# A change to a kernel

A Trainium2 kernel in Tile for eight cores. Each change is traced through the code before it is run; then its result is given, and at the end why.

## The inputs

From the reference program:

~~~python
D_MODEL = 1024
BATCH = 1
SEQ = 512
DEPTH = 2
D_MIX = D_MODEL
W_GROUP = D_MIX // 4
HEAD_DIM = 64
ROT_DIM = HEAD_DIM // 4
ROPE_THETA = 500000.0
Q_BLOCK = 128
EPS = 1e-6
DSA_HEADS = W_GROUP // HEAD_DIM
IDX_HEADS = 8
IDX_DIM = 32
IDX_ROT = IDX_DIM // 4
DSA_TOPK = 256
NSA_HEADS = W_GROUP // HEAD_DIM
CMP_LEN = 32
CMP_STRIDE = 16
SLC_BLOCK = 64
SLC_TOPN = 16
WINDOW = 512
CONV_WIDTH = 3
POOL_GROUPS = 4
POOL_WINDOWS = (2, 4, 8, 16)
POOL_CH = W_GROUP // POOL_GROUPS
D_IN = sum(w for _, w in IN_SPLITS)
kernel_name = "hybrid_parallel_dsa_nsa_conv_pool"
take_rows = jax.vmap(lambda a, i: a[i])
_drawn_inputs = setup_float32
def setup_float32(seed: int = 0) -> dict:
    key = jax.random.key(0)
    ks = jax.random.split(key, 11)
    f32 = jnp.float32
    x = jax.random.normal(ks[0], (BATCH, SEQ, D_MODEL), f32)
    norm_w = 1.0 + 0.1 * jax.random.normal(ks[1], (DEPTH, D_MODEL), f32)
    w_in = jax.random.normal(ks[2], (DEPTH, D_MODEL, D_IN), f32) * D_MODEL ** -0.5
    w_out = jax.random.normal(ks[3], (DEPTH, D_MIX, D_MODEL), f32) * D_MIX ** -0.5
    conv_w = jax.random.normal(ks[4], (DEPTH, CONV_WIDTH, W_GROUP), f32) * CONV_WIDTH ** -0.5
    pe_cmp = 0.02 * jax.random.normal(ks[5], (DEPTH, CMP_LEN, HEAD_DIM), f32)
    w_cmp_k = jax.random.normal(ks[6], (DEPTH, CMP_LEN * HEAD_DIM, HEAD_DIM), f32) * (CMP_LEN * HEAD_DIM) ** -0.5
    w_cmp_v = jax.random.normal(ks[7], (DEPTH, CMP_LEN * HEAD_DIM, HEAD_DIM), f32) * (CMP_LEN * HEAD_DIM) ** -0.5
    pool_w = jax.random.normal(ks[8], (DEPTH, POOL_GROUPS, POOL_CH, POOL_CH), f32) * POOL_CH ** -0.5
    pool_scale = 1.0 + 0.1 * jax.random.normal(ks[9], (DEPTH, W_GROUP), f32)
    final_norm_w = 1.0 + 0.1 * jax.random.normal(ks[10], (D_MODEL,), f32)
    return {"x": x, "norm_w": norm_w, "w_in": w_in, "w_out": w_out, "conv_w": conv_w,
            "pe_cmp": pe_cmp, "w_cmp_k": w_cmp_k, "w_cmp_v": w_cmp_v, "pool_w": pool_w,
            "pool_scale": pool_scale, "final_norm_w": final_norm_w}
def setup_float32(seed=0):
    import zlib
    import numpy as np
    out = dict(_drawn_inputs(seed))
    spreads = {}
    factors = {'pe_cmp': 8.0}
    for name, (base, spread) in spreads.items():
        noise = np.random.default_rng([zlib.crc32(name.encode()), seed]).standard_normal(out[name].shape)
        drawn = base * np.exp(spread * noise) if base else spread * noise
        out[name] = __import__('jax').numpy.asarray(drawn.astype(out[name].dtype))
    for name, factor in factors.items():
        out[name] = (out[name] * factor).astype(out[name].dtype)
    return out
def setup_inputs():
    return {k: jnp.asarray(v).astype(jnp.bfloat16) for k, v in setup_float32(0).items()}
~~~

## The kernel

This version passes the check below. Parts that the changes do not touch are left out, as marked.

~~~python
import ml_dtypes
import numpy as np
import concourse.bass as bass
from concourse import mybir
BF = mybir.dt.bfloat16
F32 = mybir.dt.float32
ALU = mybir.AluOpType
ACT = mybir.ActivationFunctionType
AX = mybir.AxisListType
GROUPS = [list(range(8))]
NEG = -1e30
EPS = 1e-6
L, D, T = 2, 1024, 512
CMP_N = 31
WINS = (2, 4, 8, 16)
NOSYNC = mybir.DependencyInfo(mybir.DependencyClass.NoSync, mybir.DependencyReason.DATA)
SYNC = mybir.DependencyInfo(mybir.DependencyClass.Sync, mybir.DependencyReason.DATA)
def input_shard_spec():
    return {}
BCOL, FCOL = {}, {}
def _layout(cols, widths):
    off = 0
# ... lines 23 to 27 left out
NB = NB0 + _layout({}, [])
# ... lines 29 to 33 left out
NB = _off
NF = _layout(FCOL, [("cs", 48), ("ccos", 32), ("csin", 32), ("winv", 4), ("swap", 128), ("corr", 128), ("pair", 128)])
def _tables():
    q, j = np.meshgrid(np.arange(4), np.arange(16), indexing="ij")
    f32 = np.zeros((8, 128, NF), np.float32)
    b16 = np.zeros((8, 128, NB), np.float32)
# ... lines 40 to 47 left out
    def put(tab, cols, c, name, off, val, rows=slice(None)):
        a = cols[name][0] + off
        tab[c, rows, a : a + val.shape[-1]] = val
    for c in range(8):
# ... lines 52 to 62 left out
        for ch in range(2):
# ... lines 64 to 80 left out
        for tl in range(2):
# ... lines 82 to 84 left out
            put(b16, BCOL, c, "cmpm", 32 * tl, np.tile(np.where(ok, 0, NEG), (4, 1)))
# ... lines 86 to 92 left out
    return f32, b16.astype(ml_dtypes.bfloat16)
def bc(ap, axis, n):
    v = ap.unsqueeze(axis)
    shape = list(v.shape)
    shape[axis] = n
    return v.to_broadcast(shape)
class Planner:
    def __init__(self):
        self.events, self.now, self.held, self.freed = {}, 0.0, set(), {}
    def mark(self, name):
        self.events[name] = self.now
    def unlock(self, name):
        self.held.remove(name)
        self.freed[name] = self.now
    def run(self, streams):
        free = {}
        live = [[0.0, rank, g, next(g, None)] for rank, g in enumerate(streams)]
        while True:
            best = None
            for st in live:
                want = st[3]
                if want is None:
                    continue
                if want[0] == "on":
                    if want[1] not in self.events:
                        continue
                    start = max(st[0], self.events[want[1]])
                elif want[0] == "at":
                    start = max(st[0], want[1])
                elif want[0] == "lock":
                    if want[1] in self.held:
                        continue
                    start = max(st[0], self.freed.get(want[1], 0.0))
                else:
                    start = max(st[0], free.get(want[0], 0.0))
                if best is None or (start, st[1]) < best[0]:
                    best = ((start, st[1]), st)
            if best is None:
                assert all(st[3] is None for st in live), [st[3] for st in live]
                return
            (start, _), st = best
            want = st[3]
            if want[0] in ("on", "at", "lock"):
                st[0] = start
                if want[0] == "lock":
                    self.held.add(want[1])
            else:
                free[want[0]] = start + want[1]
                st[0] = start + want[1] + 0.15
            self.now = st[0]
            st[3] = next(st[2], None)
def kernel(tc, ins, outs):
    nc = tc.nc
    out = outs[0]
    pid = nc.partition_id()
    tf, tb16 = _tables()
    f32_dram = nc.inline_tensor(tf)
# ... lines 150 to 154 left out
    ):
        def S(shape, dt, name, tag=None, bufs=1):
            return sb.tile(shape, dt, name=name, tag=tag or name.split("_")[0], bufs=bufs)
        def P(shape, dt, name, tag, bufs):
            return ps.tile(shape, dt, name=name, tag=tag, bufs=bufs)
        V, A, G, M = nc.vector, nc.scalar, nc.gpsimd, nc.tensor
        dma = nc.sync.dma_start
# ... lines 162 to 166 left out
        def after(d, *on):
            for o in on:
                tc.add_manual_dep(d.ins, o.ins.name, SYNC, reason="paced load")
        def behind(i, *on):
            for o in on:
                tc.add_manual_dep(i.ins, o.ins.name, NOSYNC, reason="issue order")
            return i
        xr = S([64, D], BF, "xr")
        xv = ins["x"].rearrange("b (q c j) d -> q (b c) j d", q=4, c=8)
        b16 = S([128, NB], BF, "b16")
        vrow = S([16, 128], BF, "vrow")
        wv = [ins["w_in"][l].rearrange("(k p) n -> p k n", p=128) for l in range(L)]
        wi_, wo, pw = [], [], []
        wc = S([128, 32, 128], BF, "wc")
        G.memset(wc[:], 0.0)
        for l in range(L):
            wi_.append(S([128, 8, 3380], BF, f"win{l}"))
            wo.append(S([128, 8, 1024], BF, f"wo{l}"))
            pw.append(S([128, 2, 128], BF, f"pw{l}"))
        vrow2 = S([16, 128], BF, "vrow2")
        perow = S([64, 128], BF, "perow")
        pev = ins["pe_cmp"].rearrange("l p d -> (l p) d")
        dma(out=b16[:, 0:NB0], in_=b16a_dram[:, :])
        dma(out=vrow[:], in_=ins["norm_w"].rearrange("l (k p) -> (l k) p", p=128))
        dma(out=wi_[0][:, 0:4, 256:680], in_=wv[0][:, 0:4, 256:680])
        for q in range(4):
            (nc.sync, nc.scalar)[q % 2].dma_start(out=xr[16 * q : 16 * q + 16, :], in_=xv[q, bass.ds(pid, 1)].rearrange("o j d -> (o j) d"))
        A.dma_start(out=vrow2[0:12, :], in_=ins["conv_w"].rearrange("l j (c p) -> (l j c) p", p=128))
        A.dma_start(out=vrow2[12:16, :], in_=ins["pool_scale"].rearrange("l (c p) -> (l c) p", p=128))
        A.dma_start(out=perow[:, 0:64], in_=pev)
        A.dma_start(out=perow[:, 64:128], in_=pev)
        for l in range(L):
            G.memset(pw[l][:], 0.0)
            for hf in range(2):
                A.dma_start(out=pw[l][64 * hf : 64 * hf + 64, :, 64 * hf : 64 * hf + 64],
                            in_=ins["pool_w"][l, hf::2].rearrange("g c d -> c g d"))
        bulk = []
        def load(dst, src, *on):
            d = dma(out=dst, in_=src)
            if len(bulk) >= 3:
                after(d, bulk[-3])
                behind(d, bulk[-1])
            after(d, *on)
            bulk.append(d)
        def load_w(l, a, b, *on):
            st = 4 if b - a > 300 else 8
            for k in range(0, 8, st):
                load(wi_[l][:, k : k + st, a:b], wv[l][:, k : k + st, a:b], *on)
        load(wi_[0][:, 4:8, 256:680], wv[0][:, 4:8, 256:680])
        dma(out=b16[:, NB0:NB], in_=b16b_dram[bass.ds(pid, 1)].rearrange("o p f -> (o p) f"))
        f32 = S([128, NF], F32, "f32")
        dma(out=f32[:], in_=f32_dram[bass.ds(pid, 1)].rearrange("o p f -> (o p) f"))
        load_w(0, 1192, 1588)
        load_w(0, 0, 256)
        load_w(0, 936, 1192)
        load_w(0, 680, 936)
        def B(name, off=0, n=None):
            a, b = BCOL[name]
            return b16[:, a + off : (b if n is None else a + off + n)]
        def F(name, off=0, n=None):
            a, b = FCOL[name]
            return f32[:, a + off : (b if n is None else a + off + n)]
        ident, ones = B("ident"), B("ones")
        E = {(0, 0): B("E", 0, 128), (1, 0): B("E", 128, 128), (1, 1): B("E", 256, 128)}
        cml = B("cml")
        vps = P([128, 16], BF, "vps", "tp", 1)
        M.transpose(vps[:], vrow[:], ident[0:16, 0:16])
        nwT = S([128, 16], F32, "nwT")
        V.tensor_copy(nwT[:], vps[:])
        xps = P([128, 8, 64], BF, "xps", "xo", 1)
        for k in range(8):
            M.transpose(xps[:, k, :], xr[:, 128 * k : 128 * k + 128], ident[0:64, 0:64])
        xsrc = xps[:]
        vec = S([128, 16], F32, "vec")
        peT = S([128, 64], BF, "peT")
        cdg, pwf, pwu = {}, {}, {}
        def early_tables():
            vps2 = P([128, 16], BF, "vps2", "big", 1)
            M.transpose(vps2[:], vrow2[:], ident[0:16, 0:16])
            V.tensor_copy(vec[:], vps2[:])
            for l in range(L):
                cdg[l] = S([128, 6, 128], BF, f"cdg{l}")
                pwf[l] = S([128, 2, 128], BF, f"pwf{l}")
                pwu[l] = S([128, 2, 128], BF, f"pwu{l}")
                for i in range(6):
                    V.tensor_scalar(out=cdg[l][:, i, :], in0=ident, scalar1=vec[:, 6 * l + i : 6 * l + i + 1], scalar2=None, op0=ALU.mult)
        def pool_tables():
            pps = P([128, 64], BF, "pps", "big", 1)
            M.transpose(pps[:], perow[:], ident[0:64, 0:64])
            V.tensor_copy(peT[:], pps[:])
            for l in range(L):
                for ch in range(2):
                    V.tensor_scalar(out=pwf[l][:, ch, :], in0=pw[l][:, ch, :], scalar1=F("winv", 2 * ch, 1), scalar2=None, op0=ALU.mult)
                    V.tensor_scalar(out=pwu[l][:, ch, :], in0=pw[l][:, ch, :], scalar1=F("winv", 2 * ch + 1, 1), scalar2=None, op0=ALU.mult)
        def rope(dst, src, c2, s2, H, half, rows, name, parts=None, eng=None):
            eng = eng or V
            m1 = S([rows, H, 2 * half], F32, f"m1{name}")
            m2 = S([rows, H, 2, half], F32, f"m2{name}")
            eng.tensor_tensor(out=m1[:], in0=src, in1=bc(c2, 1, H), op=ALU.mult)
            for i in range(2):
                eng.tensor_tensor(out=m2[:, :, i, :], in0=src[:, :, half * (1 - i) : half * (1 - i) + half],
                                in1=bc(s2[:, half * i : half * i + half], 1, H), op=ALU.mult)
            m2v = m2[:].rearrange("p h a d -> p h (a d)")
            for d, lo, hi in parts or ((dst, 0, H),):
                i = eng.tensor_tensor(out=d, in0=m1[:, lo:hi], in1=m2v[:, lo:hi], op=ALU.add)
            return i
        def gather(dst, src, pat, tag, **kw):
            with tc.collective(replica_groups=GROUPS, shared_outs=[dst], sems=1, stream=tag) as cc:
                cc.remote_dma_broadcast_einops(dst, src, remote_sem=cc.sems[0], repeat=pat, **kw)
                cc.wait_inc(cc.sems[0], 16, acquire=[dst])
# ... lines 277 to 282 left out
        for l in range(L):
# ... lines 284 to 292 left out
            if l == 0:
                early_tables()
            def proj(t, off, lo, hi, start, stop):
                for k in range(8):
                    M.matmul(t[:, off : off + hi - lo], lhsT=xw[:, k, :], rhs=w[:, k, lo:hi],
                             start=start and k == 0, stop=stop and k == 7)
            ms = P([64, 1], F32, n_("ms"), "tp", 1)
            for k in range(8):
                M.matmul(ms[:], lhsT=sq[:, k, :], rhs=ones[:, 0:1], start=k == 0, stop=k == 7)
            p0 = P([64, 512], F32, n_("p0"), "mm", 2)
            proj(p0, 0, 320, 680, True, True)
            lnr = S([64, 1], F32, n_("lnr"))
            r = S([64, 1], F32, n_("r"))
            A.activation(out=lnr[:], in_=ms[:], func=ACT.Ln, bias=epsc[0:64])
            A.activation(out=r[:], in_=lnr[:], func=ACT.Exp, scale=-0.5)
            r8 = S([64, 2], F32, n_("r8"))
            A.activation(out=r8[:, 0:1], in_=r[:], func=ACT.Copy, scale=0.125)
            A.activation(out=r8[:, 1:2], in_=r[:], func=ACT.Copy, scale=-1.0)
            rb = S([128, 64], F32, n_("rb"))
            hT = S([128, 8, 64], BF, n_("hT"))
            csr = S([64, 48], F32, n_("csr"))
            V.tensor_scalar(out=csr[:], in0=F("cs")[0:64], scalar1=r[:], scalar2=None, op0=ALU.mult)
            csq = S([64, 32], F32, n_("csq"))
            G.tensor_scalar(out=csq[:], in0=csr[:, 0:32], scalar1=0.125, scalar2=None, op0=ALU.mult)
            def rcopy(dst, src, s=None):
                A.activation(out=dst, in_=src, func=ACT.Copy, scale=r[:] if s is None else s)
            p1 = P([64, 512], F32, n_("p1"), "mm", 2)
            def proj1(ks):
                for k in ks:
                    for off, lo, hi in ((0, 1192, 1576), (384, 256, 320), (448, 1576, 1588)):
                        M.matmul(p1[:, off : off + hi - lo], lhsT=xw[:, k, :], rhs=w[:, k, lo:hi],
                                 start=k == 0 and off == 0, stop=k == 7 and off == 448)
            itok = S([64, 9, 32], BF, n_("itok"))
            idx9 = p0[:, 64:352].rearrange("p (h d) -> p h d", d=32)
# ... lines 327 to 337 left out
            X = S([64, 8, 16], BF, n_("X"))
            V.scalar_tensor_tensor(out=X[:], in0=bc(p0[:, 352:360], 2, 16), scalar=r[:], in1=bc(B("eq16")[0:64], 1, 8),
                                   op0=ALU.mult, op1=ALU.mult)
            qips = P([32, 8, 64], BF, n_("qips"), "big", 1)
            for h in range(8):
                M.transpose(qips[:, h, :], itok[:, h, :], ident[0:64, 0:64])
            qiT = S([32, 4, 8, 16], BF, n_("qiT"))
            V.tensor_copy(qiT[:], qips[:].rearrange("p h (q r) -> p q h r", q=4))
            msb = P([128, 64], F32, n_("msb"), "big", 1)
            for k in range(8):
                M.matmul(msb[:], lhsT=ones, rhs=sq[:, k, :], start=k == 0, stop=k == 7)
            proj1(range(3, 8))
            A.activation(out=rb[:], in_=msb[:], func=ACT.Ln, bias=epsc[:])
            A.activation(out=rb[:], in_=rb[:], func=ACT.Exp, scale=-0.5)
            wps = P([128, 4], F32, n_("wps"), "tp", 1)
            M.matmul(wps[:], lhsT=X[:].rearrange("p h r -> p (h r)"), rhs=B("ind")[0:64], start=True, stop=True)
            wcol = S([128, 4], F32, n_("wcol"))
            V.tensor_copy(wcol[:], wps[:])
            wsel = S([128, 4, 32], BF, n_("wsel"))
            for q in (3, 2, 1):
                G.tensor_scalar(out=wsel[:, q, :], in0=B("et", 32 * (q % 2), 32), scalar1=wcol[:, q : q + 1], scalar2=None, op0=ALU.mult)
            if l == 0:
                pool_tables()
            scw = P([128, 256], F32, n_("scw"), "oT", 1)
            scp = scw[:]
            for ln in range(0, 128, 32):
                M.matmul(scp[ln : ln + 32, :], lhsT=ident[:, ln : ln + 32], rhs=cml, start=True, stop=ln == 64,
                         tile_position=(0, ln))
            ktok = S([64, 384], BF, n_("ktok"))
            G.memset(ktok[:, 192:256], 0.0)
            k3 = p1[:, 128:512].rearrange("p (h d) -> p h d", d=128)
            kt3 = ktok[:, 0:192].rearrange("p (h d) -> p h d", d=64)
            rcopy(kt3[:, :, 16:64], k3[:, :, 16:64])
            rope(kt3[:, :, 0:16], k3[:, :, 0:16], csr[:, 0:16], csr[:, 16:32], 3, 8, 64, n_("k"))
            rcopy(ktok[:, 256:384], p1[:, 0:128])
            rcopy(vtok[:, 64:192].rearrange("p (s d) -> p s d", d=64), k3[:, 0:2, 64:128])
            gcl = S([64, 12], F32, n_("gcl"))
            V.tensor_scalar(out=gcl[:], in0=p1[:, 448:460], scalar1=r8[:, 1:2], scalar2=80.0, op0=ALU.mult, op1=ALU.min)
            p2 = P([64, 512], F32, n_("p2"), "mm", 2)
            kps = P([128, 3, 64], BF, n_("kps"), "big", 1)
            for s in range(3):
                M.transpose(kps[:, s, :], ktok[:, 128 * s : 128 * s + 128], ident[0:64, 0:64])
            kmine = S([128, 192], BF, n_("kmine"))
            V.tensor_copy(kmine[:], kps[:].rearrange("p s t -> p (s t)"))
            kall = S([128, 8, 192], BF, n_("kall"))
            vall = S([128, 4, 192], BF, n_("vall"))
            gather(kall[:], kmine[:], "R p f -> S p R f", "k")
            gather(vall[:], vtok[:], "R (q j) f -> S (R j) q f", "v", sizes={"q": 4})
            proj(p2, 256, 936, 1192, True, True)
            q8 = p2[:].rearrange("p (h d) -> p h d", d=64)
            qa = S([64, 4, 64], BF, n_("qa"))
            qb = S([64, 4, 2, 64], BF, n_("qb"))
            rcopy(qb[:, :, 0, 16:64], q8[:, 4:8, 16:64], r8[:, 0:1])
            rope(qb[:, :, 0, 0:16], q8[:, 4:8, 0:16], csq[:, 0:16], csq[:, 16:32], 4, 8, 64, n_("q"))
            G.tensor_copy(qb[:, :, 1, :], qb[:, :, 0, :])
            V.tensor_tensor(out=hT[:], in0=xw[:], in1=bc(rb[:], 1, 8), op=ALU.mult)
            def keysT(lo, hi, s, nq):
                return kall[lo:hi, :, 64 * s : 64 * s + 64].rearrange("p r (q j) -> p q r j", j=16)[:, 0:nq]
            kiq = kiall[:].rearrange("p r (q j) -> p q r j", j=16)
            lgs = {}
            for q in (3, 2, 1):
                nk = 128 * (q + 1)
                lgs[q] = P([128, 512], F32, n_(f"lg{q}"), "mm" if q == 1 else "S", 2)
                M.matmul(lgs[q][:, 0:nk], lhsT=qiT[:, q].rearrange("p h r -> p (h r)"), rhs=kiq[:, 0 : q + 1], start=True, stop=True)
            for q in (3, 2, 1):
                nk = 128 * (q + 1)
                rl = S([128, 512], BF, n_(f"rl{q}"), "rl", 2)
                if q != 2:
                    A.activation(out=rl[:, 0:nk], in_=lgs[q][:, 0:nk], func=ACT.Relu)
                else:
                    V.tensor_scalar(out=rl[:, 0:nk], in0=lgs[q][:, 0:nk], scalar1=0.0, scalar2=None, op0=ALU.max)
                for half in range(2 if q > 1 else 1):
                    ln = 64 * half + 32 * (q // 2)
                    n = min(nk - 256 * half, 256)
                    M.matmul(scp[ln : ln + 32, 0:n], lhsT=wsel[:, q, :], rhs=rl[:, 256 * half : 256 * half + n],
                             start=False, stop=q == 1 or q == 2, tile_position=(0, ln))
            sc = S([128, 256], F32, n_("sc"))
            A.copy(sc[:], scp)
            load_w(l, 1588, 1844, kie)
            for a in (1844, 2868, 2356):
                load_w(l, a, a + 512)
            load(wc[0:64, :, 0:64], ins["w_cmp_k"][l].rearrange("(p d) e -> d p e", d=64))
            load(wc[64:128, :, 64:128], ins["w_cmp_v"][l].rearrange("(p d) e -> d p e", d=64))
            for a in (4, 6, 2, 0):
                load(wo[l][:, a : a + 2], ins["w_out"][l, 128 * a : 128 * a + 256].rearrange("(k p) n -> p k n", p=128))
            if l == 0:
                load_w(1, 256, 680)
                load_w(1, 1192, 1588)
                load_w(1, 0, 256)
                load_w(1, 936, 1192)
                load_w(1, 680, 936)
            if last:
                fnw2 = S([128, 512], BF, "fnw2")
                for h in range(2):
                    dma(out=fnw2[64 * h : 64 * h + 64, :],
                        in_=ins["final_norm_w"][512 * h : 512 * h + 512].unsqueeze(0).to_broadcast([64, 512]))
            plan = Planner()
            mark, unlock = plan.mark, plan.unlock
            at = dict(cd=7.0, wc=10.0, wo=16.0)
            selb = S([128, 256], BF, n_("selb"))
            def th_sel():
                srt = S([128, 128], F32, n_("srt"))
                wk = [S([128, 256], F32, n_("wk0")), S([128, 256], F32, n_("wk1"))]
                cur = scw
                for i in range(16):
                    yield "D", 0.335
                    V.max(out=srt[:, 8 * i : 8 * i + 8], in_=cur[:])
                    if i < 15:
                        yield "D", 0.335
                        V.match_replace(out=wk[i % 2][:], in_to_replace=srt[:, 8 * i : 8 * i + 8], in_values=cur[:], imm_value=-3e38)
                        cur = wk[i % 2]
                    if i == 0:
                        mark("scw")
                yield "lock", "big"
                yield "PE", 0.45
                swp = P([128, 128], F32, n_("swp"), "big", 1)
                M.matmul(swp[:], lhsT=F("swap"), rhs=srt[:], start=True, stop=True)
                mg = S([128, 128], F32, n_("mg"))
                thr = S([128, 1], F32, n_("thr"))
                yield "D", 0.2
                V.tensor_tensor(out=mg[:], in0=srt[:], in1=swp[:, ::-1], op=ALU.max)
                unlock("big")
                yield "D", 0.2
                V.tensor_reduce(out=thr[:], in_=mg[:], axis=AX.X, op=ALU.min)
                yield "D", 0.26
                V.tensor_scalar(out=selb[:], in0=sc[:], scalar1=thr[:], scalar2=NEG, op0=ALU.is_lt, op1=ALU.mult)
                mark("selb")
            qaT = S([64, 2, 4, 32], BF, n_("qaT"))
            qbT = S([128, 2, 4, 32], BF, n_("qbT"))
            gcol = S([128, 2, 3], F32, n_("gcol"))
            def th_q():
                yield "lock", "tp"
                yield "PE", 0.2
                qps = P([128, 4, 64], BF, n_("qpsb"), "tp", 1)
                for h in range(4):
                    M.transpose(qps[:, h, :], qb[:, h].rearrange("p a d -> p (a d)"), ident[0:64, 0:64])
                yield "A", 0.26
                A.copy(qbT[:], qps[:].rearrange("p h (t r) -> p t h r", t=2))
                mark("qb")
                unlock("tp")
                gsg = S([64, 12], BF, n_("gsg"))
                ge = S([64, 12], F32, n_("ge"))
                yield "A", 0.3
                sigmoid_tail(gsg[:], ge[:], gcl[:])
                yield "lock", "tp"
                yield "PE", 0.1
                gps = P([128, 2, 3], F32, n_("gps"), "tp", 1)
                for t in range(2):
                    for h in range(4):
                        M.matmul(gps[32 * h : 32 * h + 32, t, :], lhsT=ident[0:64, 32 * t : 32 * t + 32],
                                 rhs=gsg[:, 3 * h : 3 * h + 3], start=True, stop=True)
                yield "A", 0.06
                A.copy(gcol[:], gps[:])
                unlock("tp")
                yield "PE", 1.0
                proj(p2, 0, 0, 256, True, True)
                yield "A", 0.3
                rcopy(qa[:, :, 16:64], q8[:, 0:4, 16:64], r8[:, 0:1])
                yield "D", 0.6
                rope(qa[:, :, 0:16], q8[:, 0:4, 0:16], csq[:, 0:16], csq[:, 16:32], 4, 8, 64, n_("qx"))
                yield "lock", "tp"
                yield "PE", 0.2
                qps = P([128, 4, 64], BF, n_("qpsa"), "tp", 1)
                for h in range(4):
                    M.transpose(qps[0:64, h, :], qa[:, h, :], ident[0:64, 0:64])
                yield "A", 0.26
                A.copy(qaT[:], qps[0:64].rearrange("p h (t r) -> p t h r", t=2))
                mark("qa")
                unlock("tp")
            kcT = S([64, 32], BF, n_("kcT"))
            vct = S([32, 64], BF, n_("vct"))
            def th_cmp():
                yield "at", at["wc"]
                yield "lock", "tp"
# ... lines 512 to 547 left out
            def projT(dst, i, c0, n):
                for k in range(8):
                    M.matmul(dst[:, i, :], lhsT=w[:, k, c0 : c0 + 128], rhs=hT[:, k, :], start=i == 0 and k == 0, stop=i == n - 1 and k == 7)
# ... lines 551 to 553 left out
            def th_gates():
                for part, cols in ((0, [1588, 1716, 680, 808]), (1, [2612, 2740, 3124, 3252])):
                    if part:
                        yield "at", at["cd"]
                    yield "lock", "big"
                    pg = P([128, 4, 64], F32, n_(f"pg{part}"), "big", 1)
                    for i, c0 in enumerate(cols):
                        yield "PE", 0.35
                        projT(pg, i, c0, 4)
                    s4 = slice(4 * part, 4 * part + 4)
                    yield "A", 0.26
                    A.copy(gx[:, s4], pg[:])
                    yield "A", 0.3
                    A.activation(out=gt[:, s4], in_=pg[:], func=ACT.Relu, bias=c80[:])
                    unlock("big")
                    yield "A", 0.3
                    A.activation(out=gt[:, s4], in_=gt[:, s4], func=ACT.Exp, scale=-1.0, bias=c80[:])
                    yield "A", 0.3
                    A.activation(out=gt[:, s4], in_=gt[:, s4], func=ACT.Ln, bias=1.0)
                    yield "A", 0.3
                    A.activation(out=gt[:, s4], in_=gt[:, s4], func=ACT.Exp, scale=-1.0)
                    yield "P", 0.6
                    G.tensor_tensor(out=sg[:, s4], in0=gt[:, s4], in1=gx[:, s4], op=ALU.mult)
                    mark("sg%d" % part)
            mixC = S([128, 2, 64], BF, n_("mixC"))
            mixD = S([128, 2, 64], BF, n_("mixD"))
            def th_cd():
                yield "at", at["cd"]
                yield "lock", "big"
                pc = P([128, 8, 64], F32, n_("pc"), "big", 1)
                for i, c0 in enumerate([2100, 2228, 2356, 2484, 2868, 2996, 1844, 1972]):
                    yield "PE", 0.35
                    projT(pc, i, c0, 8)
                ccx = S([128, 8, 64], F32, n_("ccx"), "xres")
                yield "A", 0.48
                A.copy(ccx[:], pc[:])
                unlock("big")
                umine = S([128, 4, 4, 16], BF, n_("umine"))
                uv = umine[:].rearrange("p q s j -> p s q j")
# ... lines 593 to 632 left out
                for ch in range(2):
                    yield "D", 0.13
                    V.scalar_tensor_tensor(out=mixD[:, ch, :], in0=t2[:, ch, :], scalar=vec[:, 12 + 2 * l + ch : 13 + 2 * l + ch],
                                           in1=sg[:, 6 + ch, :], op0=ALU.mult, op1=ALU.mult)
                mark("cd")
                unlock("tp")
            def causal(t, mr):
                return [(256 * h, 256, E[(t, h)], mr) for h in range(t + 1)]
            def branch(nm, t, lhsT, rhs, nk, masks, gate, v, acc, floor=False, late=None):
                sp = P([128, 512], F32, n_(f"sp{nm}"), "S", 2)
                yield "PE", 0.3 + 1.1 * nk / 512
                M.matmul(sp[:, 0:nk], lhsT=lhsT, rhs=rhs, start=True, stop=False)
                for i, (off, wid, ml, mr) in enumerate(masks):
                    M.matmul(sp[:, off : off + wid], lhsT=ml, rhs=mr, start=False, stop=late is None and i == len(masks) - 1)
                if late:
                    yield "on", "selb"
                    yield "PE", 0.3
                    for i, (off, wid, ml, mr) in enumerate(late):
                        M.matmul(sp[:, off : off + wid], lhsT=ml, rhs=mr, start=False, stop=i == len(late) - 1)
                nb = S([128, 1], F32, n_(f"nb{nm}"))
                yield "D", 0.07 + 0.53 * nk / 512
                V.tensor_reduce(out=nb[:], in_=sp[:, 0:nk], axis=AX.X, op=ALU.max, negate=True)
                if floor:
                    yield "P", 0.17
                    G.tensor_scalar(out=nb[:], in0=nb[:], scalar1=-NEG / 10, scalar2=None, op0=ALU.min)
                pr = S([128, nk], BF, n_(f"pr{nm}"), "pr", 2)
                sm = S([128, 1], F32, n_(f"sm{nm}"))
                yield "A", 0.25 + 0.41 * nk / 512
                A.activation(out=pr[:], in_=sp[:, 0:nk], func=ACT.Exp, bias=nb[:], accum_out=sm[:])
                rc = S([128, 1], F32, n_(f"rc{nm}"))
                yield "D", 0.07
                if floor:
                    V.tensor_scalar(out=sm[:], in0=sm[:], scalar1=1e-30, scalar2=None, op0=ALU.max)
                V.reciprocal(rc[:], sm[:])
                dg = S([128, 128], BF, n_(f"dg{nm}"), "dg", 3)
                if late:
                    yield "D", 0.16
                    V.tensor_scalar(out=dg[:], in0=ident, scalar1=rc[:], scalar2=None, op0=ALU.mult)
                else:
                    yield "P", 0.42
                    G.tensor_scalar(out=dg[:], in0=ident, scalar1=rc[:], scalar2=gate, op0=ALU.mult, op1=ALU.mult)
                nch = max(nk // 128, 1)
                kw = min(nk, 128)
                pt = P([128, 4, 128], F32, n_(f"pt{nm}"), "mm", 2)
                yield "PE", 0.1 * nch
                for c in range(nch):
                    M.matmul(pt[0:kw, c, :], lhsT=pr[:, kw * c : kw * c + kw], rhs=dg[:], start=True, stop=True)
                pb = S([128, 4, 128], BF, n_(f"pb{nm}"), "pb", 2)
                if late and nch == 4:
                    yield "A", 0.26
                    A.copy(pb[:, 0:2, :], pt[:, 0:2, :])
                    V.tensor_copy(pb[:, 2:4, :], pt[:, 2:4, :])
                else:
                    yield "A", 0.05 + 0.42 * nch / 4
                    A.copy(pb[0:kw, 0:nch, :], pt[0:kw, 0:nch, :])
                if late:
                    yield "on", "mixB"
                    if accA[0] is None:
                        accA[0] = P([128, 2, 64], F32, n_("oA"), "oT", 1)
                yield "PE", 0.1 * nch
                for c in range(nch):
                    pv = pb[0:kw, c, :].rearrange("k (a b r) -> k a b r", a=2, b=2)
                    acc[1] += 1
                    for par in range(2):
                        M.matmul(acc[0][64 * par : 64 * par + 64, :, 32 * t : 32 * t + 32], lhsT=v(c), rhs=pv[:, :, par, :],
                                 start=acc[1] == 1, stop=acc[1] == acc[2])
                if acc[1] == acc[2]:
                    mark(acc[3])
# ... lines 701 to 710 left out
            dsa = lambda t: branch(f"a{t}", t, qaT[:, t], keysT(0, 64, 1, 2 * t + 2), 256 * (t + 1), causal(t, cml), None,
                                   lambda c: vall[:, c, 0:64], accA, late=causal(t, selb[:]))
            def th_lane(first, t):
                yield "on", "scw"
                yield "on", "qb"
                if accB[0] is None:
                    accB[0] = P([128, 2, 64], F32, n_("oB"), "oT", 1)
                yield from first(0)
                yield from first(1)
                yield "on", "kc"
                yield from cmp(t)
                yield "on", "qa"
                yield from dsa(t)
            def th_mixB():
                yield "on", "oB"
                yield "on", "sg0"
                yield "D", 0.2
                V.tensor_tensor(out=mixB[:], in0=accB[0][:], in1=sg[:, 0:2], op=ALU.mult)
                mark("mixB")
# ... lines 730 to 733 left out
            def oproj(c, mix, fin):
                if last:
                    for h in range(2):
                        M.matmul(xob[0][64 * h : 64 * h + 64, :], lhsT=mix, rhs=wo[l][:, c, 512 * h : 512 * h + 512],
                                 start=False, stop=fin, tile_position=(0, 64 * h))
                else:
                    for d in range(8):
                        M.matmul(xob[0][:, 64 * d : 64 * d + 64], lhsT=wo[l][:, c, 128 * d : 128 * d + 128], rhs=mix,
                                 start=False, stop=fin and d == 7)
            def th_out():
                yield "A", 0.5
                A.copy(xhi[:], xsf)
                if last:
                    xres = S([128, 512], F32, n_("xres"))
                    yield "A", 0.5
                    A.copy(xres[:], xsf)
                    yield "P", 1.1
                    G.tensor_tensor(out=xlo[:], in0=xres[:], in1=xhi[:], op=ALU.subtract)
                xob[0] = P([128, 512], F32, n_("xo"), "xo", 1)
                yield "PE", 0.6
                if last:
                    for i, part in enumerate((xhi, xlo)):
                        for k in range(8):
                            h = k // 4
                            M.matmul(xob[0][64 * h : 64 * h + 64, 128 * (k % 4) : 128 * (k % 4) + 128], lhsT=part[:, 64 * k : 64 * k + 64],
                                     rhs=ident, start=i == 0 and k % 4 == 0, stop=False, tile_position=(0, 64 * h))
                else:
                    M.matmul(xob[0][:], lhsT=ident, rhs=xhi[:], start=True, stop=False)
                yield "at", at["wo"]
                yield "on", "cd"
                for c, mix in ((4, mixC), (5, mixC), (6, mixD), (7, mixD)):
                    yield "PE", 0.4
                    oproj(c, mix[:, c % 2, :], False)
                yield "on", "mixB"
                for c in (2, 3):
                    yield "PE", 0.4
                    oproj(c, mixB[:, c % 2, :], False)
                yield "on", "oA"
                yield "on", "sg0"
                yield "D", 0.2
                V.tensor_tensor(out=mixA[:], in0=accA[0][:], in1=sg[:, 2:4], op=ALU.mult)
                yield "PE", 0.8
                for c in range(2):
                    oproj(c, mixA[:, c, :], c == 1)
            plan.run([th_sel(), th_q(), th_lane(slc, 0), th_lane(win, 1), th_cmp(), th_cd(), th_gates(), th_mixB(), th_out()])
            ms_.__exit__(None, None, None)
            xo = xob[0]
            xsrc = xo[:].rearrange("p (k r) -> p k r", k=8)
        sqf = S([128, 512], BF, "sqf", "sq")
        ss = S([128, 1], F32, "ss")
        A.activation(out=sqf[:], in_=xo[:], func=ACT.Square, accum_out=ss[:])
# ... lines 785 to 787 left out
        A.activation(out=rf[:], in_=msf[:], func=ACT.Ln, bias=epsc[:])
        A.activation(out=rf[:], in_=rf[:], func=ACT.Exp, scale=-0.5)
# ... lines 790 to 803 left out
~~~

## The check

Each version is built for the chip and then run in the instruction-level simulator with its race detector on. The run must end, and the outputs must be finite and agree with the reference within bounds. A version can fail by a data race, a semaphore race, a deadlock, NaN or inf, wrong values, a read of memory that it has not written, or a refusal by the build. The simulator fills memory that was never written with NaN and refuses most reads of bytes that still belong to an earlier tile. Tile gives a tile its slot at its first write; tiles of one tag take their slots in the order in which the code first writes them, while other ready work may be reordered; a deadlock over slots is found when the kernel is built.

## Change 1, to the kernel above

~~~diff
--- before.py
+++ after.py
@@ -104,7 +104,7 @@
     def unlock(self, name):
         self.held.remove(name)
         self.freed[name] = self.now
-    def run(self, streams):
+    def run(self, streams, keep_warm):
         free = {}
         live = [[0.0, rank, g, next(g, None)] for rank, g in enumerate(streams)]
         while True:
@@ -137,6 +137,8 @@
                 if want[0] == "lock":
                     self.held.add(want[1])
             else:
+                if want[0] == "PE" and start > free.get("PE", start) + 0.4:
+                    keep_warm(int((start - free["PE"]) / 0.25))
                 free[want[0]] = start + want[1]
                 st[0] = start + want[1] + 0.15
             self.now = st[0]
@@ -190,16 +192,9 @@
         dma(out=vrow[:], in_=ins["norm_w"].rearrange("l (k p) -> (l k) p", p=128))
         dma(out=wi_[0][:, 0:4, 256:680], in_=wv[0][:, 0:4, 256:680])
         for q in range(4):
-            (nc.sync, nc.scalar)[q % 2].dma_start(out=xr[16 * q : 16 * q + 16, :], in_=xv[q, bass.ds(pid, 1)].rearrange("o j d -> (o j) d"))
+            (nc.scalar, nc.sync)[q % 2].dma_start(out=xr[16 * q : 16 * q + 16, :], in_=xv[q, bass.ds(pid, 1)].rearrange("o j d -> (o j) d"))
         A.dma_start(out=vrow2[0:12, :], in_=ins["conv_w"].rearrange("l j (c p) -> (l j c) p", p=128))
         A.dma_start(out=vrow2[12:16, :], in_=ins["pool_scale"].rearrange("l (c p) -> (l c) p", p=128))
-        A.dma_start(out=perow[:, 0:64], in_=pev)
-        A.dma_start(out=perow[:, 64:128], in_=pev)
-        for l in range(L):
-            G.memset(pw[l][:], 0.0)
-            for hf in range(2):
-                A.dma_start(out=pw[l][64 * hf : 64 * hf + 64, :, 64 * hf : 64 * hf + 64],
-                            in_=ins["pool_w"][l, hf::2].rearrange("g c d -> c g d"))
         bulk = []
         def load(dst, src, *on):
             d = dma(out=dst, in_=src)
@@ -217,9 +212,16 @@
         f32 = S([128, NF], F32, "f32")
         dma(out=f32[:], in_=f32_dram[bass.ds(pid, 1)].rearrange("o p f -> (o p) f"))
         load_w(0, 1192, 1588)
+        load_w(0, 936, 1192)
         load_w(0, 0, 256)
-        load_w(0, 936, 1192)
         load_w(0, 680, 936)
+        dma(out=perow[:, 0:64], in_=pev)
+        dma(out=perow[:, 64:128], in_=pev)
+        for l in range(L):
+            G.memset(pw[l][:], 0.0)
+            for hf in range(2):
+                dma(out=pw[l][64 * hf : 64 * hf + 64, :, 64 * hf : 64 * hf + 64],
+                    in_=ins["pool_w"][l, hf::2].rearrange("g c d -> c g d"))
         def B(name, off=0, n=None):
             a, b = BCOL[name]
             return b16[:, a + off : (b if n is None else a + off + n)]
@@ -229,10 +231,18 @@
         ident, ones = B("ident"), B("ones")
         E = {(0, 0): B("E", 0, 128), (1, 0): B("E", 128, 128), (1, 1): B("E", 256, 128)}
         cml = B("cml")
+        def keep_warm(n):
+            if n:
+                d = P([128, 512], F32, f"warm{len(warmed)}", "mmB", 1)
+                warmed.append(d)
+                for _ in range(n):
+                    M.matmul(d[:, 0:256], lhsT=ident, rhs=b16[:, 0:256], start=True, stop=True)
+        warmed = []
         vps = P([128, 16], BF, "vps", "tp", 1)
         M.transpose(vps[:], vrow[:], ident[0:16, 0:16])
         nwT = S([128, 16], F32, "nwT")
         V.tensor_copy(nwT[:], vps[:])
+        keep_warm(26)
         xps = P([128, 8, 64], BF, "xps", "xo", 1)
         for k in range(8):
             M.transpose(xps[:, k, :], xr[:, 128 * k : 128 * k + 128], ident[0:64, 0:64])
@@ -253,11 +263,11 @@
         def pool_tables():
             pps = P([128, 64], BF, "pps", "big", 1)
             M.transpose(pps[:], perow[:], ident[0:64, 0:64])
-            V.tensor_copy(peT[:], pps[:])
+            A.copy(peT[:], pps[:])
             for l in range(L):
                 for ch in range(2):
-                    V.tensor_scalar(out=pwf[l][:, ch, :], in0=pw[l][:, ch, :], scalar1=F("winv", 2 * ch, 1), scalar2=None, op0=ALU.mult)
-                    V.tensor_scalar(out=pwu[l][:, ch, :], in0=pw[l][:, ch, :], scalar1=F("winv", 2 * ch + 1, 1), scalar2=None, op0=ALU.mult)
+                    G.tensor_scalar(out=pwf[l][:, ch, :], in0=pw[l][:, ch, :], scalar1=F("winv", 2 * ch, 1), scalar2=None, op0=ALU.mult)
+                    G.tensor_scalar(out=pwu[l][:, ch, :], in0=pw[l][:, ch, :], scalar1=F("winv", 2 * ch + 1, 1), scalar2=None, op0=ALU.mult)
         def rope(dst, src, c2, s2, H, half, rows, name, parts=None, eng=None):
             eng = eng or V
             m1 = S([rows, H, 2 * half], F32, f"m1{name}")
@@ -296,10 +306,12 @@
                 for k in range(8):
                     M.matmul(t[:, off : off + hi - lo], lhsT=xw[:, k, :], rhs=w[:, k, lo:hi],
                              start=start and k == 0, stop=stop and k == 7)
+            if l == 0:
+                keep_warm(4)
             ms = P([64, 1], F32, n_("ms"), "tp", 1)
             for k in range(8):
                 M.matmul(ms[:], lhsT=sq[:, k, :], rhs=ones[:, 0:1], start=k == 0, stop=k == 7)
-            p0 = P([64, 512], F32, n_("p0"), "mm", 2)
+            p0 = P([64, 512], F32, n_("p0"), "mmA", 1)
             proj(p0, 0, 320, 680, True, True)
             lnr = S([64, 1], F32, n_("lnr"))
             r = S([64, 1], F32, n_("r"))
@@ -316,7 +328,7 @@
             G.tensor_scalar(out=csq[:], in0=csr[:, 0:32], scalar1=0.125, scalar2=None, op0=ALU.mult)
             def rcopy(dst, src, s=None):
                 A.activation(out=dst, in_=src, func=ACT.Copy, scale=r[:] if s is None else s)
-            p1 = P([64, 512], F32, n_("p1"), "mm", 2)
+            p1 = P([64, 512], F32, n_("p1"), "mmB", 1)
             def proj1(ks):
                 for k in ks:
                     for off, lo, hi in ((0, 1192, 1576), (384, 256, 320), (448, 1576, 1588)):
@@ -342,13 +354,14 @@
             for h in range(8):
                 M.transpose(qips[:, h, :], itok[:, h, :], ident[0:64, 0:64])
             qiT = S([32, 4, 8, 16], BF, n_("qiT"))
-            V.tensor_copy(qiT[:], qips[:].rearrange("p h (q r) -> p q h r", q=4))
             msb = P([128, 64], F32, n_("msb"), "big", 1)
             for k in range(8):
                 M.matmul(msb[:], lhsT=ones, rhs=sq[:, k, :], start=k == 0, stop=k == 7)
             proj1(range(3, 8))
+            V.tensor_copy(qiT[:], qips[:].rearrange("p h (q r) -> p q h r", q=4))
             A.activation(out=rb[:], in_=msb[:], func=ACT.Ln, bias=epsc[:])
             A.activation(out=rb[:], in_=rb[:], func=ACT.Exp, scale=-0.5)
+            V.tensor_tensor(out=hT[:], in0=xw[:], in1=bc(rb[:], 1, 8), op=ALU.mult)
             wps = P([128, 4], F32, n_("wps"), "tp", 1)
             M.matmul(wps[:], lhsT=X[:].rearrange("p h r -> p (h r)"), rhs=B("ind")[0:64], start=True, stop=True)
             wcol = S([128, 4], F32, n_("wcol"))
@@ -356,8 +369,6 @@
             wsel = S([128, 4, 32], BF, n_("wsel"))
             for q in (3, 2, 1):
                 G.tensor_scalar(out=wsel[:, q, :], in0=B("et", 32 * (q % 2), 32), scalar1=wcol[:, q : q + 1], scalar2=None, op0=ALU.mult)
-            if l == 0:
-                pool_tables()
             scw = P([128, 256], F32, n_("scw"), "oT", 1)
             scp = scw[:]
             for ln in range(0, 128, 32):
@@ -373,32 +384,17 @@
             rcopy(vtok[:, 64:192].rearrange("p (s d) -> p s d", d=64), k3[:, 0:2, 64:128])
             gcl = S([64, 12], F32, n_("gcl"))
             V.tensor_scalar(out=gcl[:], in0=p1[:, 448:460], scalar1=r8[:, 1:2], scalar2=80.0, op0=ALU.mult, op1=ALU.min)
-            p2 = P([64, 512], F32, n_("p2"), "mm", 2)
-            kps = P([128, 3, 64], BF, n_("kps"), "big", 1)
-            for s in range(3):
-                M.transpose(kps[:, s, :], ktok[:, 128 * s : 128 * s + 128], ident[0:64, 0:64])
-            kmine = S([128, 192], BF, n_("kmine"))
-            V.tensor_copy(kmine[:], kps[:].rearrange("p s t -> p (s t)"))
-            kall = S([128, 8, 192], BF, n_("kall"))
-            vall = S([128, 4, 192], BF, n_("vall"))
-            gather(kall[:], kmine[:], "R p f -> S p R f", "k")
-            gather(vall[:], vtok[:], "R (q j) f -> S (R j) q f", "v", sizes={"q": 4})
-            proj(p2, 256, 936, 1192, True, True)
-            q8 = p2[:].rearrange("p (h d) -> p h d", d=64)
-            qa = S([64, 4, 64], BF, n_("qa"))
-            qb = S([64, 4, 2, 64], BF, n_("qb"))
-            rcopy(qb[:, :, 0, 16:64], q8[:, 4:8, 16:64], r8[:, 0:1])
-            rope(qb[:, :, 0, 0:16], q8[:, 4:8, 0:16], csq[:, 0:16], csq[:, 16:32], 4, 8, 64, n_("q"))
-            G.tensor_copy(qb[:, :, 1, :], qb[:, :, 0, :])
-            V.tensor_tensor(out=hT[:], in0=xw[:], in1=bc(rb[:], 1, 8), op=ALU.mult)
-            def keysT(lo, hi, s, nq):
-                return kall[lo:hi, :, 64 * s : 64 * s + 64].rearrange("p r (q j) -> p q r j", j=16)[:, 0:nq]
+            if l == 0:
+                pool_tables()
             kiq = kiall[:].rearrange("p r (q j) -> p q r j", j=16)
             lgs = {}
             for q in (3, 2, 1):
                 nk = 128 * (q + 1)
-                lgs[q] = P([128, 512], F32, n_(f"lg{q}"), "mm" if q == 1 else "S", 2)
+                lgs[q] = P([128, 512], F32, n_(f"lg{q}"), *(("mmB", 1) if q == 1 else ("S", 2)))
                 M.matmul(lgs[q][:, 0:nk], lhsT=qiT[:, q].rearrange("p h r -> p (h r)"), rhs=kiq[:, 0 : q + 1], start=True, stop=True)
+            kps = P([128, 3, 64], BF, n_("kps"), "big", 1)
+            for s in range(3):
+                M.transpose(kps[:, s, :], ktok[:, 128 * s : 128 * s + 128], ident[0:64, 0:64])
             for q in (3, 2, 1):
                 nk = 128 * (q + 1)
                 rl = S([128, 512], BF, n_(f"rl{q}"), "rl", 2)
@@ -411,21 +407,27 @@
                     n = min(nk - 256 * half, 256)
                     M.matmul(scp[ln : ln + 32, 0:n], lhsT=wsel[:, q, :], rhs=rl[:, 256 * half : 256 * half + n],
                              start=False, stop=q == 1 or q == 2, tile_position=(0, ln))
+            kmine = S([128, 192], BF, n_("kmine"))
+            V.tensor_copy(kmine[:], kps[:].rearrange("p s t -> p (s t)"))
+            kall = S([128, 8, 192], BF, n_("kall"))
+            vall = S([128, 4, 192], BF, n_("vall"))
+            gather(kall[:], kmine[:], "R p f -> S p R f", "k")
+            gather(vall[:], vtok[:], "R (q j) f -> S (R j) q f", "v", sizes={"q": 4})
             sc = S([128, 256], F32, n_("sc"))
             A.copy(sc[:], scp)
-            load_w(l, 1588, 1844, kie)
-            for a in (1844, 2868, 2356):
-                load_w(l, a, a + 512)
+            def keysT(lo, hi, s, nq):
+                return kall[lo:hi, :, 64 * s : 64 * s + 64].rearrange("p r (q j) -> p q r j", j=16)[:, 0:nq]
+            if l == 0:
+                load_w(0, 1588, 1844, kie)
+                for a in (1844, 2868, 2356):
+                    load_w(0, a, a + 512)
             load(wc[0:64, :, 0:64], ins["w_cmp_k"][l].rearrange("(p d) e -> d p e", d=64))
             load(wc[64:128, :, 64:128], ins["w_cmp_v"][l].rearrange("(p d) e -> d p e", d=64))
             for a in (4, 6, 2, 0):
                 load(wo[l][:, a : a + 2], ins["w_out"][l, 128 * a : 128 * a + 256].rearrange("(k p) n -> p k n", p=128))
             if l == 0:
-                load_w(1, 256, 680)
-                load_w(1, 1192, 1588)
-                load_w(1, 0, 256)
-                load_w(1, 936, 1192)
-                load_w(1, 680, 936)
+                for a, b in ((256, 680), (1192, 1588), (936, 1192), (0, 256), (1588, 1844), (680, 936), (1844, 2356), (2868, 3380), (2356, 2868)):
+                    load_w(1, a, b)
             if last:
                 fnw2 = S([128, 512], BF, "fnw2")
                 for h in range(2):
@@ -433,7 +435,7 @@
                         in_=ins["final_norm_w"][512 * h : 512 * h + 512].unsqueeze(0).to_broadcast([64, 512]))
             plan = Planner()
             mark, unlock = plan.mark, plan.unlock
-            at = dict(cd=7.0, wc=10.0, wo=16.0)
+            at = dict(cd=9.0, wc=12.0, wo=16.0) if l == 0 else dict(cd=2.0, wc=4.0, wo=10.0)
             selb = S([128, 256], BF, n_("selb"))
             def th_sel():
                 srt = S([128, 128], F32, n_("srt"))
@@ -466,6 +468,21 @@
             qbT = S([128, 2, 4, 32], BF, n_("qbT"))
             gcol = S([128, 2, 3], F32, n_("gcol"))
             def th_q():
+                plan.held.add("mmA")
+                p2 = P([64, 512], F32, n_("p2"), "mmA", 1)
+                q8 = p2[:].rearrange("p (h d) -> p h d", d=64)
+                qa = S([64, 4, 64], BF, n_("qa"))
+                qb = S([64, 4, 2, 64], BF, n_("qb"))
+                yield "PE", 0.9
+                proj(p2, 256, 936, 1192, True, True)
+                yield "A", 0.3
+                rcopy(qb[:, :, 0, 16:64], q8[:, 4:8, 16:64], r8[:, 0:1])
+                yield "PE", 0.9
+                proj(p2, 0, 0, 256, True, True)
+                yield "D", 0.6
+                rope(qb[:, :, 0, 0:16], q8[:, 4:8, 0:16], csq[:, 0:16], csq[:, 16:32], 4, 8, 64, n_("q"))
+                yield "P", 0.34
+                G.tensor_copy(qb[:, :, 1, :], qb[:, :, 0, :])
                 yield "lock", "tp"
                 yield "PE", 0.2
                 qps = P([128, 4, 64], BF, n_("qpsb"), "tp", 1)
@@ -475,6 +492,11 @@
                 A.copy(qbT[:], qps[:].rearrange("p h (t r) -> p t h r", t=2))
                 mark("qb")
                 unlock("tp")
+                yield "A", 0.3
+                rcopy(qa[:, :, 16:64], q8[:, 0:4, 16:64], r8[:, 0:1])
+                yield "D", 0.6
+                rope(qa[:, :, 0:16], q8[:, 0:4, 0:16], csq[:, 0:16], csq[:, 16:32], 4, 8, 64, n_("qx"))
+                unlock("mmA")
                 gsg = S([64, 12], BF, n_("gsg"))
                 ge = S([64, 12], F32, n_("ge"))
                 yield "A", 0.3
@@ -489,12 +511,6 @@
                 yield "A", 0.06
                 A.copy(gcol[:], gps[:])
                 unlock("tp")
-                yield "PE", 1.0
-                proj(p2, 0, 0, 256, True, True)
-                yield "A", 0.3
-                rcopy(qa[:, :, 16:64], q8[:, 0:4, 16:64], r8[:, 0:1])
-                yield "D", 0.6
-                rope(qa[:, :, 0:16], q8[:, 0:4, 0:16], csq[:, 0:16], csq[:, 16:32], 4, 8, 64, n_("qx"))
                 yield "lock", "tp"
                 yield "PE", 0.2
                 qps = P([128, 4, 64], BF, n_("qpsa"), "tp", 1)
@@ -558,7 +574,7 @@
                     yield "lock", "big"
                     pg = P([128, 4, 64], F32, n_(f"pg{part}"), "big", 1)
                     for i, c0 in enumerate(cols):
-                        yield "PE", 0.35
+                        yield "PE", 0.24
                         projT(pg, i, c0, 4)
                     s4 = slice(4 * part, 4 * part + 4)
                     yield "A", 0.26
@@ -582,7 +598,7 @@
                 yield "lock", "big"
                 pc = P([128, 8, 64], F32, n_("pc"), "big", 1)
                 for i, c0 in enumerate([2100, 2228, 2356, 2484, 2868, 2996, 1844, 1972]):
-                    yield "PE", 0.35
+                    yield "PE", 0.24
                     projT(pc, i, c0, 8)
                 ccx = S([128, 8, 64], F32, n_("ccx"), "xres")
                 yield "A", 0.48
@@ -640,7 +656,7 @@
                 return [(256 * h, 256, E[(t, h)], mr) for h in range(t + 1)]
             def branch(nm, t, lhsT, rhs, nk, masks, gate, v, acc, floor=False, late=None):
                 sp = P([128, 512], F32, n_(f"sp{nm}"), "S", 2)
-                yield "PE", 0.3 + 1.1 * nk / 512
+                yield "PE", 0.2 + 0.6 * nk / 512
                 M.matmul(sp[:, 0:nk], lhsT=lhsT, rhs=rhs, start=True, stop=False)
                 for i, (off, wid, ml, mr) in enumerate(masks):
                     M.matmul(sp[:, off : off + wid], lhsT=ml, rhs=mr, start=False, stop=late is None and i == len(masks) - 1)
@@ -673,7 +689,8 @@
                     G.tensor_scalar(out=dg[:], in0=ident, scalar1=rc[:], scalar2=gate, op0=ALU.mult, op1=ALU.mult)
                 nch = max(nk // 128, 1)
                 kw = min(nk, 128)
-                pt = P([128, 4, 128], F32, n_(f"pt{nm}"), "mm", 2)
+                yield "lock", "mmA"
+                pt = P([128, 4, 128], F32, n_(f"pt{nm}"), "mmA", 1)
                 yield "PE", 0.1 * nch
                 for c in range(nch):
                     M.matmul(pt[0:kw, c, :], lhsT=pr[:, kw * c : kw * c + kw], rhs=dg[:], start=True, stop=True)
@@ -685,6 +702,7 @@
                 else:
                     yield "A", 0.05 + 0.42 * nch / 4
                     A.copy(pb[0:kw, 0:nch, :], pt[0:kw, 0:nch, :])
+                unlock("mmA")
                 if late:
                     yield "on", "mixB"
                     if accA[0] is None:
@@ -775,7 +793,7 @@
                 yield "PE", 0.8
                 for c in range(2):
                     oproj(c, mixA[:, c, :], c == 1)
-            plan.run([th_sel(), th_q(), th_lane(slc, 0), th_lane(win, 1), th_cmp(), th_cd(), th_gates(), th_mixB(), th_out()])
+            plan.run([th_sel(), th_q(), th_cd(), th_cmp(), th_lane(slc, 0), th_lane(win, 1), th_gates(), th_mixB(), th_out()], keep_warm)
             ms_.__exit__(None, None, None)
             xo = xob[0]
             xsrc = xo[:].rearrange("p (k r) -> p k r", k=8)
~~~

### Trace

1. The hunks in the diff's order.
 - Planner: `run` takes `keep_warm`, and calls it on a PE gap above 0.4.
 - Loads: the `xr` queues swap; the `perow` and `pw` loads move to sync, after the w_in loads; 936:1192 precedes 0:256.
 - `keep_warm`: new tag `mmB`, one PSUM slot, written by matmul from `ident` and `b16[:, 0:256]`; called with 26 and with 4.
 - `pool_tables`: evacuation on ScalarE, products on GpSimd, call placed later.
 - Tag `mm` (2 slots) becomes `mmA` (1) and `mmB` (1): p0, p2 and pt on mmA; p1, lg1 and warm on mmB.
 - The `qiT` copy moves behind msb and `proj1`; the `hT` product moves earlier.
 - kps goes after the lg matmuls; kmine and the k, v gathers go after the scw matmuls.
 - Layer 1's weight loads are all issued in layer 0.
 - `th_q` now holds both p2 projections under lock `mmA`; `branch` locks `mmA` for pt.
 - Time estimates, `at` values and stream order change.

2. PSUM total. The printed tags were tp 1, xo 1, big 1, mm 2, S 2, oT 1, which is 8 banks. Now mmA 1 and mmB 1 stand in for mm 2: still 8. Each `[128, 512]` F32 tile is 2048 bytes, one bank. The left-out parts of `th_cmp` and `th_cd` are not printed, so their tags cannot be listed here.

3. Does `keep_warm` read written bytes? The operands are `ident` and `b16[:, 0:256]`. Both `b16[:, 0:NB0]` and `b16[:, NB0:NB]` are loaded by lines above the first call, so wherever NB0 lies (`_layout` is left out) every one of the 256 columns has a DMA ahead of it. The output `d[:, 0:256]` is 1024 bytes within one bank, bf16 operands, start and stop both True. Nothing reads d, so its unwritten half and its values do not matter.

4. Slot chain of mmB. Layer 0: warm0 (26 matmuls), warm1 (4), p1, lg1, then the plan's warm tiles; layer 1: p1, lg1, warm tiles. p1's printed readers are the `rcopy` lines, the k `rope` and `gcl`, all above `lgs[1]`. lg1's reader is the q=1 Relu, above the plan. Warm tiles have TensorE as their only accessor. Each first write therefore waits only on earlier lines.

5. Can a warm matmul spoil an open accumulation? It is emitted between other streams' matmuls, for instance between `oproj` calls on xo. Per the Trainium skill's PSUM page, `first_mm` clears bits only in the bank of its output, and mmB's bank holds no open group then, since p1 and lg1 are finished before the plan. The count is at least 1: a gap over 0.4 divided by 0.25. On the first PE request `free.get("PE", start)` returns start, so the test is false and `free["PE"]` is not read.

6. Tag big around the moved copy: qips, msb, pps (layer 0), kps. msb's first write needs qips released, yet `V.tensor_copy(qiT[:], qips...)` now stands below msb and `proj1`. Is that a cycle? The copy needs qips's transposes and the qiT slot; in layer 1 the latter waits for layer 0's lg matmuls. None of these depends on msb or on proj1. The release hangs on accessors in the whole trace, and the copy is ready work while the msb matmul is not, so the scheduler can issue the copy and then msb. No other VectorE instruction that needs msb stands before it: `hT` needs rb but comes after the copy. The line order is unusual, but the dependency graph has no loop.

7. The rest of big. msb is read by the `Ln` activation above pps. pps is read by `A.copy(peT[:], pps[:])` before kps. kps is read by the kmine copy, emitted before the plan's swp, pg and pc. Those three are taken under lock `big`.

8. `hT` moved: it reads xw and rb, and rb's `Exp` line is directly above. Layer 1's write waits for layer 0's `projT` readers. The move is sound.

9. `pool_tables` on GpSimd: pw, winv and pwf are all in SBUF, so GpSimd meets no PSUM operand; the PSUM read is by ScalarE. The pw DMAs follow `G.memset(pw[l][:], 0.0)`, with WAW tracked. pwf and pwu are made in `early_tables`, called earlier; peT is first needed in the plan.

10. p2's two groups. `proj(p2, 256, 936, 1192, True, True)` fills columns 256..511; A reads part; then `proj(p2, 0, 0, 256, True, True)` starts a new group in the same bank; only then does the q `rope` read `q8[:, 4:8, 0:16]`. Is that half lost? The PSUM page says the start clears bits, not data, and the first group needs no further accumulation. Columns 256..511 keep their sums. Engine overlap on the bank is serialised by Tile's same-bank tracking within the tensor, so rcopy, proj and rope run in turn.

11. Lock mmA. `live` calls `next` on each stream, so `plan.held.add("mmA")` runs before any request is granted. p2's last reader is the qx `rope`, then `unlock("mmA")`. In `branch`, the lock precedes the pt tile, and `unlock` follows every pt reader, including both halves of the nch == 4 copy. First writes go p0, p2, pt, pt and so on, each after its predecessor's last read. p0's visible readers (idx9, X) are above; lines 327 to 337 are left out.

12. Can the planner stall? th_q holds mmA while it asks for `tp`. Holders of tp are th_cd, which printed code releases after mark "cd", and th_cmp, whose middle is left out. th_gates supplies sg and asks for big alone. A lane holds mmA across PE and A requests only, with no lock or event inside. Through the printed streams no circle forms. mark "qb" and "qa" both still occur, and each `tp` lock in th_q has its unlock.

13. Names: p2, q8, qa and qb are now local to th_q, and their printed uses are all there. `kall`, `vall` and `keysT` are defined before the `dsa` lambda runs. vtok and kmine are written before their gathers.

14. Weights for layer 1: 256-680, 1192-1588, 936-1192, 0-256, 1588-1844, 680-936, 1844-2356, 2868-3380, 2356-2868 cover 0..3380 without a hole, into `wi_[1]`, a separate tile. Layer 0 retains its four late pieces. The bulk chain only points backwards. Layer 1's wc load waits for layer 0's readers as a tracked WAR, and th_cmp of layer 0 does not wait for it.

15. Weighing. No certain fault was met. The riskiest change is the qiT copy behind msb in the single big slot; it is closed by the copy depending only on qips's transposes. Next is the q rope after p2's second start, closed by start clearing bits and not data. The remaining doubt lies in left-out streams and the scheduler. The forecast is a pass.

Verdict before the run: it passes the check (chance of passing: 79 in 100).

### Result

The version passed the check.

## Why change 1 passed

A near version read memory that it had not written, or went out of bounds:

~~~text
concourse.bass_interp.WorkerFailure: Worker process crashed during simulation: 1 (exit code 1), 2 (exit code 1), 3 (exit code 1), 4 (exit code 1), 5 (exit code 1), 7 (exit code 1), 8 (exit code 1)
Worker 1 raised ValueError: xr_115: access pattern [[16384, 4], [1, 16384]] at element offset 0, with 2-byte elements, spans bytes [0, 32768) of each partition, counted from the tensor's first byte there, but the tensor's bytes there are [0, 2048). On trn2 a run past the end does not wrap into the next partition: it lands on whatever is allocated after the tensor in the same one. Keep the access inside the tensor, or allocate one tensor that covers the whole range
[cut]
~~~

From that version to this one:

~~~diff
--- before.py
+++ after.py
@@ -192,5 +192,6 @@
         dma(out=vrow[:], in_=ins["norm_w"].rearrange("l (k p) -> (l k) p", p=128))
         dma(out=wi_[0][:, 0:4, 256:680], in_=wv[0][:, 0:4, 256:680])
-        xd = A.dma_start(out=xr[:].rearrange("(q j) d -> q j d", q=4), in_=xv[:, bass.ds(pid, 1)].rearrange("q o j d -> q (o j) d"))
+        for q in range(4):
+            (nc.scalar, nc.sync)[q % 2].dma_start(out=xr[16 * q : 16 * q + 16, :], in_=xv[q, bass.ds(pid, 1)].rearrange("o j d -> (o j) d"))
         A.dma_start(out=vrow2[0:12, :], in_=ins["conv_w"].rearrange("l j (c p) -> (l j c) p", p=128))
         A.dma_start(out=vrow2[12:16, :], in_=ins["pool_scale"].rearrange("l (c p) -> (l c) p", p=128))
~~~

The place closest to the near version's failure is the load of `xr`. `xr` is `[64, D]` in BF, 1024 elements, so 2048 bytes in each partition. The near version wrote it in one DMA through `xr[:].rearrange("(q j) d -> q j d", q=4)`. That makes dim 0 four steps of sixteen rows, 16384 elements, and moves the step over single rows into a later dim. The message prints it as `[[16384, 4], [1, 16384]]`, a span of `[0, 32768)` bytes where the tensor has `[0, 2048)`: 16 rows of 2048 bytes laid along one partition. The message says that a run past the tensor's end stays in its partition, and the Trainium skill's DMA page gives the rule: an SBUF-side pattern takes its partition from dim 0 alone, and later steps run on inside that partition.

In the passing version the loop `for q in range(4)` writes `xr[16 * q : 16 * q + 16, :]`. Dim 0 then steps one row over 16 partitions and the free dim is 1024 elements, all inside the tensor. The four slices cover partitions 0 to 63. The source `xv[q, bass.ds(pid, 1)]` becomes `j d`, 16 by 1024, a matching shape. The blocking by q stays on the DRAM side. Change 1 only swaps which queue, `nc.scalar` or `nc.sync`, takes each slice.

The new slot order also holds: the `qiT` copy needs qips's transposes and, in layer 1, the end of layer 0's reads of the qiT slot. Neither depends on msb, so msb's wait for the single `big` slot is met.

On a chip. No chip run of this version is shown, and a pass in the simulator leaves that open.

The trace in hindsight. The forecast was right. Steps 6, 10 and 11 carried it: the `big` slot has no dependency loop, p2's second start clears bits and not data, and lock `mmA` covers every pt reader. The `xr` hunk, on which the near version failed, was listed in step 1 and never tested for its partition step.

Step 1 is false in "Layer 1's weight loads are all issued in layer 0": only the w_in pieces are. The `wc` and `wo[l]` loads stand outside `if l == 0` and are still issued in each layer. Step 15 is false in "the copy depending only on qips's transposes": as step 6 says, the copy also needs the qiT slot, which in layer 1 waits for layer 0's lg matmuls. Neither slip touches the forecast.

Step 12 leaned on the left-out middle of `th_cmp`, and step 2 on left-out tags. The pass settles both for the build and simulator: no planner stall, no slot deadlock, and unlisted tags fit PSUM.

To carry over. When a DMA into SBUF is merged or split by blocks of partitions, write out the SBUF side's [step, count] pairs: dim 0 alone may step partitions, and the later dims must stay inside the tensor's bytes in one partition.
